# A change to a kernel

A Trainium2 kernel in raw Bass. Each change is traced through the code before it is run; then its result is given, and at the end why.

## The inputs

From the reference program:

~~~python
D_MODEL = 2048
BATCH = 1
SEQ = 256
DEPTH = 2
PLE_DIM = 256
EPS = 1e-6
RW_HEAD_DIM = 64
RW_WIDTH = D_MODEL // 4
RW_HEADS = RW_WIDTH // RW_HEAD_DIM
RW_DECAY_RANK = 32
RW_AAA_RANK = 32
RW_GATE_RANK = 96
RW_LN_EPS = 64e-5
RW_COLS = 3 * RW_WIDTH + RW_DECAY_RANK + RW_AAA_RANK + RW_GATE_RANK
GD_HEAD_DIM = 128
GD_WIDTH = 3 * D_MODEL // 8
GD_HEADS = GD_WIDTH // GD_HEAD_DIM
GD_CONV = 5
GD_CHUNK = 64
GD_COLS = 4 * GD_WIDTH + 4 * GD_HEADS
ML_V_DIM = 128
ML_QK_DIM = 64
ML_WIDTH = D_MODEL - RW_WIDTH - GD_WIDTH
ML_HEADS = ML_WIDTH // ML_V_DIM
ML_CHUNK = 64
ML_GATE_CAP = 15.0
ML_COLS = 2 * ML_HEADS * ML_QK_DIM + 2 * ML_WIDTH + 4 * ML_HEADS
N_IN = RW_COLS + GD_COLS + ML_COLS
D_FF = 11 * D_MODEL // 4
FFN_CONV = 3
kernel_name = "hybrid_rwkv7_gdn_mlstm_encoder"
~~~

The reference program's inputs, by name, type and shape:

~~~text
x: float32 [1, 256, 2048]
p: float32 [2, 1, 256, 256]
norm_mix: float32 [2, 2048]
w_in: float32 [2, 2048, 7120]
rw_shift_mu: float32 [2, 2, 1696]
rw_w0: float32 [2, 2, 512]
rw_w2: float32 [2, 2, 32, 512]
rw_a0: float32 [2, 2, 512]
rw_a2: float32 [2, 2, 32, 512]
rw_g2: float32 [2, 96, 512]
rw_k_k: float32 [2, 512]
rw_k_a: float32 [2, 512]
rw_r_k: float32 [2, 8, 64]
rw_ln_g: float32 [2, 512]
rw_ln_b: float32 [2, 512]
gd_conv_w: float32 [2, 5, 2304]
gd_a_log: float32 [2, 2, 6]
gd_dt_bias: float32 [2, 2, 6]
gd_norm_g: float32 [2, 128]
ml_i_bias: float32 [2, 2, 6]
ml_f_bias: float32 [2, 2, 6]
ml_norm_g: float32 [2, 768]
w_out: float32 [2, 2048, 2048]
norm_ffn: float32 [2, 2048]
w_up: float32 [2, 2048, 11264]
ffn_conv_w: float32 [2, 3, 11264]
ffn_conv_b: float32 [2, 11264]
w_down: float32 [2, 5632, 2048]
norm_ple: float32 [2, 2048]
w_ple_gate: float32 [2, 2048, 2048]
w_ple_proj: float32 [2, 256, 2048]
norm_final: float32 [2048]
~~~

## The kernel

This version passes the check below. Parts that the changes do not touch are left out, as marked.

~~~python
from contextlib import ExitStack
import math
import concourse.bass as bass
from concourse import mybir
from concourse.bass import ds
F32 = mybir.dt.float32
F32R = mybir.dt.float32r
BF16 = mybir.dt.bfloat16
I16 = mybir.dt.int16
ALU = mybir.AluOpType
ACT = mybir.ActivationFunctionType
AX_X = mybir.AxisListType.X
P = 128
EPS = 1e-6
RW_LN_EPS = 64e-5
ML_GATE_CAP = 15.0
KAPPA = math.exp(-0.5)
def trunk(nc, x, p, norm_mix, w_in, rw_shift_mu, rw_w0, rw_w2, rw_a0, rw_a2, rw_g2, rw_k_k, rw_k_a,
          rw_r_k, rw_ln_g, rw_ln_b, gd_conv_w, gd_a_log, gd_dt_bias, gd_norm_g, ml_i_bias, ml_f_bias,
          ml_norm_g, w_out, norm_ffn, w_up, ffn_conv_w, ffn_conv_b, w_down, norm_ple, w_ple_gate,
          w_ple_proj, norm_final, out):
    DEPTH, D, N_IN = w_in.shape
    T = x.shape[1]
    NT = T // P
    KT = D // P
    RW = rw_w0.shape[2]
    RC = RW // P
    RD, RG = rw_w2.shape[2], rw_g2.shape[1]
    GH = gd_a_log.shape[2]
    GW = GH * P
    MH = ml_i_bias.shape[2]
    MW = MH * P
    GP, MP = GH // 2, MH // 2
    TAPS, FTAPS = gd_conv_w.shape[1], ffn_conv_w.shape[1]
    FF = w_down.shape[1]
    FT = FF // P
    PLE = p.shape[3]
    assert NT == 2 and GP == MP and rw_a2.shape[2] == RD and 2 * RD <= 64 and GH % 2 == 0 and MH % 2 == 0
    RING, KS = 4, 2
    KSLOTS = KT // KS
# ... lines 41 to 44 left out
    GT_W, MT_W = GW + 4 * GH, 2 * MW + 4 * MH
    assert MT_C0 + MT_W == N_IN
    blocks = [("rw", b, RW_C0 + RW * b, [P] * RC) for b in range(3)]
# ... lines 48 to 52 left out
    NB = len(blocks)
    def width(block):
        if block[0] == "lora":
            return 2 * RD + P
        return sum(block[3]) if block[3] else (GT_W // 2 if block[0] == "gdt" else MT_W // 4)
    NO = D // 512
    NU = FT // 4
    SL_IN = 0
    SL_OUT = SL_IN + KSLOTS * NB
    SL_UP = SL_OUT + KSLOTS * NO
    SL_DOWN = SL_UP + 2 * KSLOTS * NU
    SL_PLE = SL_DOWN + NO * FT // KS
    SL = SL_PLE + KSLOTS * NO
    AHEAD = RING - 1
    def slot_width(slot):
        return width(blocks[slot // KSLOTS]) if slot < SL_OUT else 512
# ... lines 69 to 75 left out
    PT = -(-NR // P)
    with ExitStack() as ctx:
        def mono(ap, k=None):
            return ap.rearrange("p a c -> p (a c)")
        def sem(name):
            return ctx.enter_context(nc.semaphore(name))
        place = nc.sbuf_base // 32 * 32 + 32
        def at(name, shape, offset, dt=F32):
            return nc.alloc_sbuf_tensor_at(name, shape, dt, offset=offset)
        def sb(name, shape, dt=F32):
            nonlocal place
            tensor = at(name, shape, place, dt)
            place += -(-math.prod(shape[1:]) * (2 if dt == BF16 else 4) // 32) * 32
            return tensor
        H = sb("H", [P, NT, D])
# ... lines 91 to 96 left out
        UA = at("UA", [P, KT, T], u_place)
# ... lines 98 to 109 left out
        LEVELS = 7
# ... lines 111 to 135 left out
        Z = sb("Z", [P, zwords])
        scores = [sb("scores0", [P, 4, 4, P]), at("scores1", [P, 4, 4, P], sc1_place)]
        TN = [sb(f"TN{d}", [P, 4, P]) for d in range(2)]
        TT = [sb(f"TT{d}", [P, 4, P]) for d in range(2)]
        XS = [sb(f"XS{d}", [P, 4, P]) for d in range(2)]
        AR = [at(f"AR{d}", [P, NT, 2, P], sc1_place + 8192 + 2048 * d) for d in range(2)]
        KB = [at(f"KB{d}", [P, 2, T], sc1_place + 12288 + 2048 * d) for d in range(2)]
# ... lines 143 to 146 left out
        YB = sb("YB", [P, NT, D])
# ... lines 148 to 150 left out
        def zpart(n):
            nonlocal o
            o += n
            return Z[:, o - n:o]
# ... lines 155 to 165 left out
        ewg = [UA[:, 2 + 2 * j:4 + 2 * j, :] for j in range(2)]
        mln = UA[:, 6:9, :].rearrange("p k t -> p (k t)")[:, 0:MW]
        V1 = UA[:, 9:12, :].rearrange("p k t -> p (k t)")[:, 0:NT * 2 * (P + 2)]\
            .rearrange("p (j h c) -> p j h c", j=NT, h=2)
        mrow = [cs[d][0:MH, 0:T] for d in range(2)]
        mo = mono(KB[0][:, :, :]).rearrange("p (k c) -> p k c", c=P)
        msq = mono(KB[1][:, :, :]).rearrange("p (k c) -> p k c", c=P)
        uf = [XS[d][:, 2:4, :] for d in range(2)]
        S0 = [XS[d][:, 0:2, :] for d in range(2)]
        ufg = [scores[d][:, 2, 2:4, :] for d in range(2)]
        S0g = [scores[d][:, 2, 0:2, :] for d in range(2)]
        pT = XS[0][:, :, :].rearrange("p a c -> p (a c)").rearrange("p (k t) -> p k t", t=T)
        ps = [ctx.enter_context(nc.psum_tensor(f"ps{i}", [P, 512], F32)) for i in range(8)]
        NAMES = """consts masks h_in rows_in mixp_in pin_in proj_in nf_in row_free mixp_free w2_in mln_in
            landed0 landed1 landed2 landed3 hi_ready lo_ready slot_done par_turned par_ready h_ready h_chunk rms_ready rstd_ready u_ready0 u_ready1 ut_psum ut_hi ut_ready
            blk_scaled blk_evac lora_act lora_psum lora_ready gate_psum gate_ready
            rw_sq rw_ssq rw_rn rw_vt rw_vtc rw_cs rw_exp rw_cf rw_coef rw_coefc rw_ops rw_sc rw_masked rw_pv rw_rf
            inv_t1 inv_t1p inv_tn1 inv_x inv_xs inv_t inv_tn inv_tt0 inv_tt1
            rw_u rw_uf rw_state rw_s0 rw_pv2 rw_rf2 rw_u2 rw_uf2 rw_y rw_yc rw_var rw_rstd rw_done
            gd_sp gd_ln gd_gl gd_cum gd_cumc gd_exp gd_silu gd_sq gd_ssq gd_rn gd_vt gd_vtc gd_qk gd_kt gd_ktc gd_sc
            gd_gb gd_arg gd_d gd_dm gd_nt gd_rhs gd_u gd_uf gd_state gd_s0 gd_ks gd_rs gd_us gd_usc gd_y gd_yc
            gd_ss gd_rstd gd_done
            ml_x ml_tanh ml_f ml_ln ml_g ml_rt ml_rows ml_back ml_backc ml_expm ml_sig ml_in ml_sc ml_mb ml_arg ml_d
            ml_dm ml_p ml_num ml_numc ml_ss ml_rstd ml_done
            yt_psum yt_hi yt_ready up_gact up_gconv up_silu up_vact up_vconv up_done p_turned pt_ready ple_psum ple_sig
            fin_out out_done""".split()
        S = {n: sem(n) for n in NAMES}
        block = ctx.enter_context(nc.Block())
        FIRST = (0, NT - 1)
        LAST_COL = (P - 1, 0)
        LEV = LEVELS - 1
        assert LEV % 2 == 0
        def bc(ap, n):
            return ap.unsqueeze(2).to_broadcast([ap.shape[0], ap.shape[1], n])
        def bmid(ap, n):
            return ap.unsqueeze(1).to_broadcast([ap.shape[0], n, ap.shape[1]])
        w_in_v = w_in.rearrange("l (k p) n -> l p k n", p=P)
        w_out_v = w_out.rearrange("l (k p) n -> l p k n", p=P)
        w_up_v = w_up.rearrange("l (k p) n -> l p k n", p=P)
        w_down_v = w_down.rearrange("l (k p) n -> l p k n", p=P)
        w_pg_v = w_ple_gate.rearrange("l (k p) n -> l p k n", p=P)
        ROW_SRC = (("norm0", lambda L: norm_mix[L].rearrange("(c p) -> c p", p=P), KT),
# ... lines 208 to 222 left out
        def row_pieces():
            for name, src, n in ROW_SRC:
                r, done = rows[name], 0
                while done < n:
                    k = min(n - done, P - (r + done) % P)
                    yield done, (r + done) // P, (r + done) % P, k, src
                    done += k
        ROWS_TOTAL = 16 * len(list(row_pieces()))
        def mixer_params(L):
            yield lnp[:, 0, :], rw_ln_g[L].partition_broadcast(P)
            yield lnp[:, 1, :], rw_ln_b[L].partition_broadcast(P)
            yield gdn[:, :], gd_norm_g[L].partition_broadcast(P)
            for i, src in enumerate((gd_dt_bias, gd_a_log, ml_i_bias, ml_f_bias)):
                yield gpar[:, i, :], src[L].rearrange("d h -> (d h)").partition_broadcast(P)
        MIXP_TOTAL = 16 * len(list(mixer_params(0)))
        def ml_flat(d):
            return scores[d][:, :, :, :].rearrange("p a b c -> p (a b c)")[:, 0:4 * T]\
                .rearrange("p (h j t) -> p h j t", h=2, j=2)
        def ml_diag(d):
            flat = scores[d][:, :, :, :].rearrange("p a b c -> p (a b c)")
            return [flat[:, h * 2 * T:(h + 1) * 2 * T].rearrange("p (u c) -> p u c", c=P)[:, 0:4:3, :] for h in range(2)]
        def third(ap, k):
            return ap.rearrange("p (k c) -> p k c", k=k)
        def up_buf(g):
            return YB[:, 1, 4 * T * g:4 * T * (g + 1)].rearrange("p (c t) -> p c t", t=T)
        @block.sync
        def _(sp):
            for t in range(NT):
                sp.dma_start(H[:, t, :], x[0, t * P:(t + 1) * P, :]).then_inc(S["h_in"], 16)
            with sp.Fori(0, DEPTH) as L:
                base = sp.snap(L * SL)
                def load(slot, src, w, n):
                    sp.wait_ge(S["lo_ready"], n + (slot + 1))
                    sp.dma_start(ring[:, slot % RING, :, 0:w], src).then_inc(S[f"landed{slot % RING}"], 16)
# ... lines 257 to 272 left out
                for i in range(NO):
                    for k in range(KSLOTS):
                        if i == 0 and k == AHEAD:
                            sp.wait_ge(S["rw_done"], L * RC + RC)
                            sp.dma_start(mln, ml_norm_g[L].partition_broadcast(P)).then_inc(S["mln_in"], 16)
                        load(SL_OUT + KSLOTS * i + k, w_out_v[L, :, KS * k:KS * k + KS, 512 * i:512 * i + 512], 512, base)
# ... lines 279 to 302 left out
        def _(pool):
            def sel(dst, src, op, base, pattern, cm, fill=0.0):
                return pool.affine_select(out=dst, in_=src, compare_op=op, fill=fill, base=base,
                                          pattern=pattern, channel_multiplier=cm)
# ... lines 307 to 338 left out
            with pool.Fori(0, DEPTH) as L:
                with pool.Fori(0, GP) as i:
                    n = pool.snap(L * (2 * GP) + i * 2)
                    for d in range(2):
                        pool.wait_ge(S["gd_d"], n + (d + 1))
                        pool.tensor_tensor(scores[d][:, 0, :, :], scores[d][:, 0, :, :], bmid(negstrict[d][:], 4),
                                           ALU.mult)
                        pool.tensor_tensor(scores[d][:, 1, :, :], scores[d][:, 1, :, :], bmid(incl[d][:], 4),
                                           ALU.mult).then_inc(S["gd_dm"], 1)
                    for d in range(2):
                        pool.wait_ge(S["ml_d"], n + (d + 1))
# ... lines 350 to 362 left out
        def _(pe):
# ... lines 364 to 368 left out
            def mm(o_, a, b, start, stop):
                return pe.matmul(o_, a, b, start=start, stop=stop, skip_group_check=True)
            def turn(o_, a):
                n = a.shape[0]
                return pe.transpose(o_, a, ident[0:n, 0:n])
            def slot_wait(base, slot):
                pe.wait_ge(S["lo_ready"], base + (RING + slot + 1))
            def product(o_, a, b, first, last):
                mm(o_, a[0], b[0], first, False)
                mm(o_, a[0], b[1], False, False)
                return mm(o_, a[1], b[0], False, last)
            def wparts(slot, kk, lo, n):
                return tuple(w[:, slot % RING, kk, lo:lo + n] for w in (whi, wlo))
            def turn_rows(src, psum_sem):
                for g in range(4):
                    for t in range(NT):
                        if psum_sem == "ut_psum" and g % 2 == 0:
                            pe.wait_ge(S[f"u_ready{t}"], uq + (g // 2 + 1))
                        for c in range(4):
                            last = turn(ps[2 * g + t][:, c * P:(c + 1) * P], src[:, t, (4 * g + c) * P:(4 * g + c + 1) * P])
                        last.then_inc(S[psum_sem], 1)
# ... lines 390 to 406 left out
            def rw_prepare(c, n, stage):
                if stage == 0:
                    pe.wait_ge(S["rw_sq"], n + 1)
                    mm(ps[7][:, 0:T], headones[:], ch[:, 2, :], True, True).then_inc(S["rw_ssq"], 1)
                    for t in range(NT):
                        last = turn(ps[3][:, t * P:(t + 1) * P], ch[:, 0, t * P:(t + 1) * P])
                    last.then_inc(S["rw_vt"], 1)
                if stage == 1:
                    pe.wait_ge(S["rw_cf"], n + 1)
                    for t in range(NT):
                        last = mm(ps[7][:, 2 * t:2 * t + 2], ch[:, 3, t * P:(t + 1) * P], headones[:, 0:P:64], True, True)
                    last.then_inc(S["rw_coef"], 1)
            def invert_start(m2, d):
                pe.wait_ge(S["inv_t1"], m2 + (d + 1))
                for j in range(4):
                    last = turn(ps[4 * d + 1][:, j * P:(j + 1) * P], TT[d][:, j, :])
                last.then_inc(S["inv_t1p"], 1)
# ... lines 424 to 448 left out
            with pe.Fori(0, DEPTH) as L:
# ... lines 450 to 459 left out
                for i, (kind, b, c0, tiles) in enumerate(blocks):
# ... lines 461 to 463 left out
                    for k in range(KSLOTS):
# ... lines 465 to 468 left out
                        for c in range(len(tiles or ())):
                            off = 2 * RD * c if kind == "lora" else P * c
                            for kk in range(KS):
                                u = KS * k + kk
# ... lines 473 to 485 left out
                for j in range(2):
                    for c in range(RC):
# ... lines 488 to 490 left out
                        last.then_inc(S["lora_psum"], 1)
                pe.wait_ge(S["lora_ready"], L * 8 + 8)
                for t in range(NT):
                    last = mm(ps[t][:, :], zlora[0:RG, 1, t * P:(t + 1) * P], g2sb, True, True)
                last.then_inc(S["gate_psum"], 1)
                def gate_sums():
                    pe.wait_ge(S["gd_gl"], L + 1)
                    for d in range(2):
                        for t in range(NT):
                            mm(ps[7][:, 2 * GH * t + GH * d:2 * GH * t + GH * d + GH], incl[d][:],
                               gates[:, 0, t, GH * d:GH * d + GH], True, True)
                    for t in range(NT):
                        last = mm(ps[7][:, 64 + 2 * GH * t:64 + 2 * GH * (t + 1)], ones[:], gates[:, 0, t, :], True, True)
                    last.then_inc(S["gd_cum"], 1)
                def rw_pair(c, more):
                    n = pe.snap(L * RC + c)
                    n2 = pe.snap(n * 2)
                    m2 = pe.snap(L * (2 * (RC + GP)) + c * 2)
                    pe.wait_ge(S["rw_vtc"], n + 1)
                    pe.wait_ge(S["rw_coefc"], n + 1)
                    for d in range(2):
                        pe.wait_ge(S["rw_ops"], n2 + (d + 1))
                        for h in range(2):
                            for t in range(NT):
                                for j in range(2):
                                    hp = slice(64 * h, 64 * h + 64)
                                    last = mm(ps[4 * d + 2 * h + t][:, j * T:(j + 1) * T], KB[d][hp, j, t * P:(t + 1) * P],
                                              AR[d][hp, t, :, :], True, True)
                        last.then_inc(S["rw_sc"], 1)
                    for d in range(2):
                        F = FIRST[d]
                        pe.wait_ge(S["rw_masked"], n2 + (d + 1))
                        for h in range(2):
                            mm(ps[4 * d + 3][:, 64 * h:64 * h + 64], scores[d][:, 2 * h + F, 0, :],
                               Vt[:, F, 64 * h:64 * h + 64], True, True)
                        for j in range(2):
                            last = turn(ps[4 * d + 3][:, T + j * P:T + (j + 1) * P], KB[d][:, j, F * P:(F + 1) * P])
# ... lines 528 to 532 left out
                    for d in range(2):
                        F = FIRST[d]
                        pe.wait_ge(S[f"inv_tt{d}"], m2 * (LEV // 2) + LEV)
                        pe.wait_ge(S["rw_rf"], n2 + (d + 1))
                        for h in range(2):
                            last = mm(ps[4 * d][:, 64 * h:64 * h + 64], TT[d][:, 2 * h + F, :], rf[d][:, 0, 64 * h:64 * h + 64],
                                      True, True)
                        last.then_inc(S["rw_u"], 1)
                    for d in range(2):
                        F = FIRST[d]
                        pe.wait_ge(S["rw_uf"], n2 + (d + 1))
                        mm(ps[4 * d + 1][:, 0:P], KBt[d][:, 0, :], Vt[:, F, :], True, False)
                        mm(ps[4 * d + 1][:, 0:P], KBt[d][:, 1, :], uf[d][:, 0, :], False, True).then_inc(S["rw_state"], 1)
                    for d in range(2):
                        B = 1 - FIRST[d]
                        pe.wait_ge(S["rw_s0"], n2 + (d + 1))
                        mm(ps[4 * d + 2][:, 0:P], AR[d][:, B, 0, :], S0[d][:, 0, :], True, False)
                        for h in range(2):
                            last = mm(ps[4 * d + 2][:, 64 * h:64 * h + 64], scores[d][:, 2 * h + B, 0, :],
                                      Vt[:, B, 64 * h:64 * h + 64], False, h == 1)
                        last.then_inc(S["rw_pv2"], 1)
                    for d in range(2):
                        B = 1 - FIRST[d]
                        pe.wait_ge(S["rw_rf2"], n2 + (d + 1))
                        for h in range(2):
                            last = mm(ps[4 * d][:, P + 64 * h:P + 64 * h + 64], TT[d][:, 2 * h + B, :],
                                      rf[d][:, 1, 64 * h:64 * h + 64], True, True)
                        last.then_inc(S["rw_u2"], 1)
                    if more:
                        pe.wait_ge(S["rw_vtc"], n + 2)
                        pe.wait_ge(S["rw_coefc"], n + 2)
                    else:
                        pe.wait_ge(S["gd_cumc"], L + 1)
                    for d in range(2):
                        F, B = FIRST[d], 1 - FIRST[d]
                        pe.wait_ge(S["rw_uf2"], n2 + (d + 1))
                        y = ps[4 * d + 3]
                        mm(y[:, B * P:(B + 1) * P], AR[d][:, B, 1, :], S0[d][:, 0, :], True, False)
                        for t, u in ((B, 1), (F, 0)):
                            for h in range(2):
                                o_ = y[:, t * P + 64 * h:t * P + 64 * h + 64]
                                mm(o_, scores[d][:, 2 * h + t, 1, :], Vt[:, t, 64 * h:64 * h + 64], False, False)
                                last = mm(o_, scores[d][:, 2 * h + t, 3, :], uf[d][:, u, 64 * h:64 * h + 64], False, True)
                        last.then_inc(S["rw_y"], 1)
                pe.wait_ge(S["gate_ready"], L + 1)
                rw_prepare(0, pe.snap(L * RC), 0)
                rw_prepare(0, pe.snap(L * RC), 1)
                with pe.Fori(0, RC - 1) as c:
                    rw_pair(c, True)
                rw_pair(RC - 1, False)
                pe.wait_ge(S["ml_g"], L + 1)
                for j in range(2):
                    for d in range(2):
                        for t in range(NT):
                            last = turn(ps[j][0:MH, d * T + t * P:d * T + (t + 1) * P],
                                        gy[:, 0, t, 2 * MH * j + MH * d:2 * MH * j + MH * d + MH])
                last.then_inc(S["ml_rt"], 1)
                pe.wait_ge(S["ml_rows"], L + 1)
                for j, rowt in enumerate((TN[0], TT[0])):
                    rr = mono(rowt[0:MH, :, :], 4)
                    for d in range(2):
                        for t in range(NT):
                            q = (4 * j + 2 * d + t) * MH
# ... lines 596 to 628 left out
                with pe.Fori(0, GP) as i:
# ... lines 630 to 649 left out
                    for d in range(2):
                        for h in range(2):
                            for t in range(NT):
# ... lines 653 to 657 left out
                                last = mm(ps[4 * d][:, o_], lb, ident[:], False, True)
                        last.then_inc(S["gd_gb"], 1)
                    for d in range(2):
                        invert_start(m2, d)
                    pe.wait_ge(S["gd_nt"], n2 + 2)
                    pe.wait_ge(S["gd_vtc"], n + 1)
                    pe.wait_ge(S["gd_ktc"], n + 1)
                    invert(m2, lambda d, j: scores[d][:, 2, j, :], {lv: lambda lv=lv: ml_pair(n, n2, lv) for lv in (1, 2, 4)})
                    for d in range(2):
                        F = FIRST[d]
                        pe.wait_ge(S[f"inv_tt{d}"], m2 * (LEV // 2) + LEV)
                        pe.wait_ge(S["gd_rhs"], n2 + (d + 1))
                        for h in range(2):
                            last = mm(ps[4 * d][:, h * P:(h + 1) * P], TT[d][:, 2 * h + F, :], TN[d][:, 2 * h + F, :], True, True)
                        last.then_inc(S["gd_u"], 1)
                    for d in range(2):
                        F = FIRST[d]
                        pe.wait_ge(S["gd_uf"], n2 + (d + 1))
                        for h in range(2):
                            last = mm(ps[4 * d + 1][:, h * P:(h + 1) * P], XS[d][:, h, :], ufg[d][:, h, :], True, True)
                        last.then_inc(S["gd_state"], 1)
                    ml_pair(n, n2, 5)
                    for d in range(2):
                        B = 1 - FIRST[d]
                        pe.wait_ge(S["gd_s0"], n2 + (d + 1))
                        for j in range(2):
                            for h in range(2):
                                last = mm(ps[4 * d + 2][:, (2 * j + h) * P:(2 * j + h + 1) * P], AR[h][:, B, j, :],
                                          S0g[d][:, h, :], True, True)
                        last.then_inc(S["gd_ks"], 1)
                    for d in range(2):
                        B = 1 - FIRST[d]
                        pe.wait_ge(S["gd_rs"], n2 + (d + 1))
                        for h in range(2):
                            last = mm(ps[4 * d][:, (2 + h) * P:(3 + h) * P], TT[d][:, 2 * h + B, :], rf[d][:, h, :], True, True)
                        last.then_inc(S["gd_us"], 1)
                    pe.wait_ge(S["ml_numc"], n2 + 2)
                    for d in range(2):
# ... lines 696 to 698 left out
                    for d in range(2):
                        B = 1 - FIRST[d]
                        pe.wait_ge(S["gd_usc"], n2 + (d + 1))
                        for h in range(2):
                            j = 2 * h + B
                            last = mm(ps[4 * d + 3][:, j * P:(j + 1) * P], scores[d][:, 3, j, :], KBt[d][:, h, :], True, True)
                        last.then_inc(S["gd_y"], 1)
                pe.wait_ge(S["gd_done"], L * GP + GP)
                turn_rows(YB, "yt_psum")
# ... lines 708 to 727 left out
                def last_channels(i, k):
                    if i == 0 and k == (FT - 4) // KS:
                        pe.wait_ge(S["up_done"], L * NU + (NU + 1))
# ... lines 731 to 740 left out
                def before(i):
                    if i >= 2:
                        pe.wait_ge(S["h_chunk"], L * (3 * NO) + (3 * NO + i - 1))
                def after(i):
                    if i == 0:
                        pe.wait_ge(S["proj_in"], L * 16 + 16)
                    for t in range(NT):
                        for k in range(PLE // P):
                            last = mm(ps[4 * (i % 2) + 2 + t][:, :], pT[:, k, t * P:(t + 1) * P],
                                      projw[:, k, 512 * i:512 * i + 512], k == 0, k == PLE // P - 1)
                    last.then_inc(S["ple_psum"], 1)
                token_product(uhi, ulo, SL_PLE, base, KT, lambda i, t: 4 * (i % 2) + t, before, after)
        @block.scalar
        def _(act):
            act.wait_ge(S["consts"], 1)
            def a(o_, i_, f, **kw):
                return act.activation(o_, i_, f, **kw)
            def squares(n, i, junk):
                act.drain()
                act.wait_ge(S["h_chunk"], n + (i + 1))
                for t in range(NT):
                    k = NO * t + i
                    if t:
                        act.drain()
                    a(junk, H[:, t, 512 * i:512 * i + 512], ACT.Square, accum_out=ssum[:, k:k + 1])
            def rms(q):
                for t in range(NT):
                    act.drain()
                    a(small[:, 12:12 + NO], ssum[:, NO * t:NO * (t + 1)], ACT.Copy, accum_out=small[:, t:t + 1])
                act.drain()
                return a(small[:, 2:2 + NT], small[:, 0:NT], ACT.Sqrt, scale=1.0 / D, bias=epsb[:, 0:1])\
                    .then_inc(S["rms_ready"], 1)
            def normalise(q):
                act.wait_ge(S["rstd_ready"], q)
                for h in range(2):
                    cols = slice(h * D // 2, (h + 1) * D // 2)
                    a(YB[:, 1, cols], H[:, 1, cols], ACT.Copy, scale=small[:, 5:6]).then_inc(S["u_ready1"], 1)
            def rsqrt(o_, i_, scale, bias):
                a(o_, i_, ACT.Ln, scale=scale, bias=bias)
                act.drain()
                return a(o_, o_, ACT.Exp, scale=-0.5)
            def rw_prepare(n, n2, stage):
                if stage == 0:
                    act.wait_ge(S["rw_ssq"], n + 1)
                    rsqrt(ch[:, 3, :], ps[7][:, 0:T], 1.0, epsb[:, 0:1]).then_inc(S["rw_rn"], 1)
                    act.wait_ge(S["rw_vt"], n + 1)
                    a(mono(Vt[:, 2:4, :], 2), ps[3][:, 0:T], ACT.Copy).then_inc(S["rw_vtc"], 1)
                if stage in (1, 2):
                    d = stage - 1
                    act.wait_ge(S["rw_cs"], n2 + stage)
                    a(ew[d][:, 0, :], cs[d][:, :], ACT.Exp, scale=-KAPPA)
                    a(ew[d][:, 1, :], cs[d][:, :], ACT.Exp, scale=KAPPA)
                    a(ew[d][:, 2, :], ew[d][:, 2, :], ACT.Exp, scale=-KAPPA)
                    a(mid[d][:, 3:4], mid[d][:, 2:3], ACT.Exp, scale=-KAPPA).then_inc(S["rw_exp"], 1)
# ... lines 795 to 809 left out
            def split_hi(base, landed, first, end):
                for slot in range(first, min(end, SL)):
                    w = slot_width(slot)
                    act.wait_ge(S[f"landed{slot % RING}"], landed + 16 * (slot // RING + 1))
                    act.wait_ge(S["slot_done"], base + (slot + 1))
                    a(whi[:, slot % RING, :, 0:w], ring[:, slot % RING, :, 0:w], ACT.Copy).then_inc(S["hi_ready"], 1)
            def turned_hi(psum_sem, hi_sem, q8, row=None):
                for g in range(4):
                    for t in range(NT):
                        act.wait_ge(S[psum_sem], q8 + (2 * g + t + 1))
                        bank = third(ps[2 * g + t][:, :], 4)
                        if row is None:
                            last = a(uhi[:, 4 * g:4 * g + 4, t * P:(t + 1) * P], bank, ACT.Copy)
                        for c in range(4 if row is not None else 0):
                            k = 4 * g + c
                            last = a(uhi[:, k, t * P:(t + 1) * P], bank[:, c, :], ACT.Copy, scale=par[:, row + k:row + k + 1])
                        last.then_inc(S[hi_sem], 1)
            for i in range(NO - 1):
                squares(0, i, mono(XS[1][:, :, :]))
            with act.Fori(0, DEPTH) as L:
                sl = act.snap(L * SL)
                la = act.snap(L * (16 * SL // RING))
                split_hi(sl, la, 0, AHEAD)
                squares(act.snap(L * (3 * NO)), NO - 1, mono(XS[1][:, :, :]))
                rms(L * 3 + 1)
                normalise(L * 3 + 1)
                NSC = sum(b[0] in ("rw", "lora", "gdq") for b in blocks)
                act.wait_ge(S["par_ready"], L + 1)
                turned_hi("ut_psum", "ut_hi", act.snap(L * 24), rows["norm0"])
                def activated(i):
                    kind, b = blocks[i][:2]
                    if kind in ("rw", "mlq") or (kind, b) == ("mlt", 0):
                        return
                    act.wait_ge(S["blk_evac"], L * NB + (i + 1))
                    if kind == "lora":
                        a(zlora[0:RD, 0, :], zlora[0:RD, 0, :], ACT.Tanh)
                        a(zlora[0:RG, 1, :], zlora[0:RG, 1, :], ACT.Sigmoid).then_inc(S["lora_act"], 1)
                    if kind == "gdq":
                        z = zgd[:, 3 * b:3 * b + 3, :]
                        a(z, z, ACT.Silu)
                    if kind == "gdt":
                        z = zgt[:, :, GT_W // 2 * b:min(GW, GT_W // 2 * (b + 1))]
                        a(z, z, ACT.Silu).then_inc(S["gd_silu"], 1)
                    if kind == "mlt":
                        z = zmt[:, :, max(MW, MT_W // 4 * b):min(2 * MW, MT_W // 4 * (b + 1))]
                        a(z, z, ACT.Sigmoid).then_inc(S["ml_sig"], 1)
                for i, (kind, b, c0, tiles) in enumerate(blocks):
                    end = SL_IN + KSLOTS * (i + 1)
                    split_hi(sl, la, end - KSLOTS + AHEAD, end + AHEAD)
                    if i:
                        activated(i - 1)
                    if kind not in ("rw", "lora", "gdq"):
                        continue
                    act.wait_ge(S["slot_done"], sl + (RING + end))
                    for c, w in enumerate(tiles):
                        if kind == "rw":
                            sc, dst = mu_mid[:, RC * b + c:RC * b + c + 1], zrw[:, RC * b + c, :]
                        elif kind == "lora":
                            sc, dst = mu_mid[0:w, 3 * RC + c:3 * RC + c + 1], zlora[0:w, c, :]
                        else:
# ... lines 870 to 873 left out
                for j, nm in enumerate(("w0", "a0")):
                    for c in range(RC):
                        act.wait_ge(S["lora_psum"], L * 8 + (4 * j + c + 1))
                        for d in range(2):
                            col = rows[nm] + RC * d + c
                            last = a(swa[:, j, d, c, :], ps[4 * j + c][:, d * T:(d + 1) * T], ACT.Sigmoid,
                                     bias=par[:, col:col + 1])
                        last.then_inc(S["lora_ready"], 1)
                act.wait_ge(S["gate_psum"], L + 1)
                for t in range(NT):
                    last = a(sgate[:, t, :], ps[t][:, :], ACT.Copy)
                last.then_inc(S["gate_ready"], 1)
                activated(NB - 1)
                def gate_factors(lv):
# ... lines 888 to 906 left out
                def rw_pair(c, more):
                    n = act.snap(L * RC + c)
                    n2 = act.snap(n * 2)
                    m2 = act.snap(L * (2 * (RC + GP)) + c * 2)
                    t1(m2, (lambda lv: rw_prepare(n + 1, n2 + 2, lv - 2)) if more else gate_factors)
                    for src, dst, k, done in (("rw_u", uf, 0, "rw_uf"), ("rw_pv2", rf, 1, "rw_rf2"), ("rw_u2", uf, 1, "rw_uf2")):
                        for d in range(2):
                            bank = {"rw_u": ps[4 * d][:, 0:P], "rw_pv2": ps[4 * d + 2][:, 0:P], "rw_u2": ps[4 * d][:, P:2 * P]}[src]
                            act.wait_ge(S[src], n2 + (d + 1))
                            a(dst[d][:, k, :], bank, ACT.Copy).then_inc(S[done], 1)
                    act.wait_ge(S["rw_var"], n + 1)
                    rsqrt(st[:, 2, :], st[:, 1, :], 1.0 / 64, epsb[:, 1:2]).then_inc(S["rw_rstd"], 1)
                for stage in range(3):
                    rw_prepare(act.snap(L * RC), act.snap(L * (2 * RC)), stage)
# ... lines 921 to 925 left out
                def ml_pair(n2, lv):
                    if lv == 2:
                        for d in range(2):
                            act.wait_ge(S["ml_arg"], n2 + (d + 1))
                            a(ml_flat(d), ml_flat(d), ACT.Exp, scale=-1.0).then_inc(S["ml_d"], 1)
                with act.Fori(0, GP) as i:
# ... lines 932 to 945 left out
                    for d in range(2):
                        act.wait_ge(S["gd_arg"], n2 + (d + 1))
                        a(scores[d][:, 0:2, :, :], scores[d][:, 0:2, :, :], ACT.Exp).then_inc(S["gd_d"], 1)
                    t1(m2, lambda lv: ml_pair(n2, lv))
                    for src, dst, lo, done in (("gd_u", ufg, 0, "gd_uf"), ("gd_us", KBt, T, "gd_usc")):
# ... lines 951 to 1001 left out
        def _(v):
# ... lines 1003 to 1006 left out
            MUL, ADD, SUB, MAX, MIN = ALU.mult, ALU.add, ALU.subtract, ALU.max, ALU.min
            def norm(q):
                v.wait_ge(S["rms_ready"], q)
                v.reciprocal(small[:, 4:4 + NT], small[:, 2:2 + NT]).then_inc(S["rstd_ready"], 1)
                v.drain()
                for h in range(2):
                    cols = slice(h * D // 2, (h + 1) * D // 2)
                    v.tensor_scalar(YB[:, 0, cols], H[:, 0, cols], small[:, 4:5], None, MUL).then_inc(S["u_ready0"], 1)
            def split_lo(base, first, end):
                for slot in range(first, min(end, SL)):
                    w = slot_width(slot)
                    v.wait_ge(S["hi_ready"], base + (slot + 1))
                    v.tensor_tensor(wlo[:, slot % RING, :, 0:w], ring[:, slot % RING, :, 0:w],
                                    whi[:, slot % RING, :, 0:w].bitcast(F32), SUB).then_inc(S["lo_ready"], 1)
# ... lines 1021 to 1033 left out
            def add_taps(groups):
                for k in range(len(groups[0][2])):
                    for psum, z, taps in groups:
                        off, w = taps[k]
                        lo, hi = max(0, -off), T - max(0, off)
                        last = v.scalar_tensor_tensor(z[:, lo:hi], psum[:, lo + off:hi + off], w, z[:, lo:hi], MUL, ADD)
                    if k < len(groups[0][2]) - 1:
                        v.drain()
                return last
            def residual(slot0, kt, sl):
                for i in range(NO):
                    end = slot0 + kt // KS * (i + 1)
                    split_lo(sl, end - kt // KS + AHEAD, end + AHEAD)
                    v.wait_ge(S["slot_done"], sl + (RING + end))
                    for t in range(NT):
                        hh = H[:, t, 512 * i:512 * i + 512]
                        last = v.tensor_tensor(hh, hh, ps[2 * i + t][:, :], ADD)
                    last.then_inc(S["h_chunk"], 1)
                v.drain().then_inc(S["h_ready"], 1)
            def invert_start(d, nt):
                v.drain()
                v.tensor_tensor(TT[d][:, :, :], nt, bmid(lev[1 - d][:, 0, :], 4), MUL).then_inc(S["inv_t1"], 1)
# ... lines 1056 to 1068 left out
            def head_squares(fam, y, sq, st):
                v.drain()
                v.tensor_tensor(sq, y, y, MUL)
                v.drain()
                v.tensor_reduce(st[:, 1, :], sq, AX_X, ADD).then_inc(S[fam + "_ss"], 1)
            def head_out(i, n, fam, y, st, gain, gate, col):
                v.wait_ge(S[fam + "_rstd"], n + 1)
                v.tensor_tensor(y, y, bc(st[:, 2, :], P), MUL)
                v.drain()
                for h in range(2):
                    v.tensor_tensor(y[:, 2 * h:2 * h + 2, :], y[:, 2 * h:2 * h + 2, :], gain(h), MUL)
                v.drain()
                o4 = y.rearrange("p (h t) c -> p h t c", h=2)
                for t in range(NT):
                    last = v.tensor_tensor(YB[:, t, ds(i * T + col, T)].rearrange("p (h c) -> p h c", h=2), o4[:, :, t, :],
                                           gate(t), MUL)
                last.then_inc(S[fam + "_done"], 1)
            with v.Fori(0, DEPTH) as L:
# ... lines 1087 to 1100 left out
                NSC = sum(b[0] in ("rw", "lora", "gdq") for b in blocks)
                for i, (kind, b, c0, tiles) in enumerate(blocks):
# ... lines 1103 to 1105 left out
                    if kind in ("rw", "lora", "gdq"):
                        nsc += 1
                        v.wait_ge(S["blk_scaled"], L * NSC + nsc)
                        groups = []
                        for c, w in enumerate(tiles):
# ... lines 1111 to 1139 left out
                def rw_prepare(c, n, stage):
                    r_, k_, v_ = zrw[:, c, :], zrw[:, c + RC, :], zrw[:, c + 2 * RC, :]
                    def pcol(name):
                        return par[:, ds(c + rows[name], 1)]
                    if stage == 0:
                        v.tensor_copy(ch[:, 0, :], v_)
                        v.tensor_scalar(ch[:, 1, :], k_, pcol("k_k"), None, MUL)
                        v.drain()
                        v.tensor_tensor(ch[:, 2, :], ch[:, 1, :], ch[:, 1, :], MUL).then_inc(S["rw_sq"], 1)
                    if stage in (1, 2):
                        d = stage - 1
                        sw = ew[d][:, 0, :]
                        v.tensor_copy(sw, swa[:, 0, d, c, :])
                        v.drain()
                        for t in range(NT):
                            o_, i_ = cs[d][:, t * P:(t + 1) * P], sw[:, t * P:(t + 1) * P]
                            if d:
                                o_, i_ = o_[:, ::-1], i_[:, ::-1]
                            v.tensor_tensor_scan(o_, i_, i_, 0.0, ADD, ALU.bypass)
                        v.drain()
                        v.tensor_copy(mid[d][:, 0:NT], cs[d][:, P // 2 - 1 + d:T:P])
                        v.drain()
                        for t in range(NT):
                            tt = cs[d][:, t * P:(t + 1) * P]
                            v.tensor_scalar(tt, tt, mid[d][:, t:t + 1], None, SUB)
                        v.drain()
                        F = FIRST[d]
                        e = F * P + LAST_COL[d]
                        v.tensor_tensor(mid[d][:, 2:3], cs[d][:, e:e + 1], mid[d][:, 1 - F:2 - F], ADD)
                        v.tensor_tensor(ew[d][:, 2, :], cs[d][:, :], sw, SUB).then_inc(S["rw_cs"], 1)
                    if stage == 3:
                        v.wait_ge(S["rw_rn"], n + 1)
                        v.tensor_tensor(ch[:, 4, :], ch[:, 1, :], ch[:, 3, :], MUL)
                        for d in range(2):
                            v.tensor_scalar(ch[:, 5, :], swa[:, 1, d, c, :], 1.0, pcol("k_a"), SUB, MUL)
                            v.drain()
                            v.scalar_tensor_tensor(KB[d][:, 0, :], ch[:, 5, :], 1.0, k_, ADD, MUL)
                            v.tensor_tensor(KB[d][:, 1, :], ch[:, 4, :], swa[:, 1, d, c, :], MUL)
                            v.drain()
                    if stage == 4:
                        v.tensor_tensor(ch[:, 3, :], KB[0][:, 0, :], KB[1][:, 0, :], ADD)
                        v.drain()
                        v.tensor_tensor(ch[:, 3, :], ch[:, 3, :], r_, MUL)
                        v.drain()
                        v.tensor_scalar(ch[:, 3, :], ch[:, 3, :], pcol("r_k"), None, MUL).then_inc(S["rw_cf"], 1)
                    if stage == 5:
                        for d in range(2):
                            v.wait_ge(S["rw_exp"], n * 2 + (d + 1))
                            v.tensor_tensor(KB[d][:, :, :], KB[d][:, :, :], bmid(ew[d][:, 1, :], 2), MUL)
                def rw_coefficients(n):
                    v.wait_ge(S["rw_coef"], n + 1)
                    v.tensor_copy(coef[:, :, :].rearrange("p t h -> p (t h)"), ps[7][:, 0:2 * NT]).then_inc(S["rw_coefc"], 1)
                def rw_operands(c, n):
                    v.wait_ge(S["rw_vtc"], n + 1)
                    v.tensor_copy(Vt[:, 0:2, :], Vt[:, 2:4, :])
                    for d in range(2):
                        v.tensor_copy(mid[d][:, 4:5], mid[d][:, 3:4])
                        v.scalar_tensor_tensor(AR[d][:, :, 0, :], third(ch[:, 4, :], 2), -1.0, third(ew[d][:, 2, :], 2), MUL, MUL)
                        v.tensor_tensor(AR[d][:, :, 1, :], third(zrw[:, c, :], 2), third(ew[d][:, 0, :], 2), MUL)\
                            .then_inc(S["rw_ops"], 1)
                NG, NM = 2 * GH, 2 * MH
# ... lines 1201 to 1232 left out
                def rw_pair(c, more):
# ... lines 1234 to 1252 left out
                    for d in range(2):
                        v.wait_ge(S["rw_state"], n2 + (d + 1))
                        v.scalar_tensor_tensor(S0[d][:, 0, :], ps[4 * d + 1][:, 0:P], mid[d][:, 4:5], headones[:, :], MUL, MUL)\
                            .then_inc(S["rw_s0"], 1)
                    if more:
                        rw_coefficients(n + 1)
                    o2 = mono(OL[:, 0:2, :], 2)
                    v.wait_ge(S["rw_y"], n2 + 1)
                    v.tensor_copy(o2, ps[3][:, 0:T])
                    v.drain()
                    v.wait_ge(S["rw_y"], n2 + 2)
                    v.tensor_tensor(o2, o2, ps[7][:, 0:T], ADD)
                    if more:
# ... lines 1266 to 1271 left out
                    v.drain()
                    v.tensor_scalar(st[:, 0, :], st[:, 0, :], 1.0 / 64, None, MUL)
                    v.drain()
                    v.tensor_tensor(t4, h4, bc(st[:, 0, :], 64), SUB)
                    v.drain()
                    v.tensor_tensor(q4, t4, t4, MUL)
                    v.drain()
                    v.tensor_reduce(st[:, 1, :], q4, AX_X, ADD).then_inc(S["rw_var"], 1)
                    v.wait_ge(S["rw_rstd"], n + 1)
                    v.tensor_tensor(t4, t4, bc(st[:, 2, :], 64), MUL)
                    v.drain()
                    tt = OT[:, 0:2, :]
                    v.tensor_tensor(tt, tt, bmid(lnp[:, 0, ds(c * P, P)], 2), MUL)
                    v.drain()
                    v.tensor_tensor(tt, tt, bmid(lnp[:, 1, ds(c * P, P)], 2), ADD)
                    v.drain()
                    v.tensor_tensor(tt, tt, OL[:, 2:4, :], ADD)
                    v.drain()
                    v.tensor_tensor(YB[:, :, ds(c * P, P)], tt, sgate[:, :, ds(c * P, P)], MUL).then_inc(S["rw_done"], 1)
                v.wait_ge(S["gate_ready"], L + 1)
                v.wait_ge(S["mixp_in"], L * MIXP_TOTAL + MIXP_TOTAL)
                for stage in range(6):
                    rw_prepare(0, v.snap(L * RC), stage)
                rw_coefficients(v.snap(L * RC))
                rw_operands(0, v.snap(L * RC))
                v.drain()
                with v.Fori(0, RC - 1) as c:
                    rw_pair(c, True)
                rw_pair(RC - 1, False)
                v.memset(V1[:, :, :, P:P + 1], 1.0)
                gflat = gates[:, :, :, :].rearrange("p k t g -> p (k t g)").rearrange("p (a h) -> p a h", h=GH)
                v.wait_ge(S["ml_rt"], L + 1)
                lf_r, F_r, e_r, M_r, m_r = (mono(b_[0:MH, :, :], 4) for b_ in (XS[0], XS[1], TN[0], TN[1], TT[0]))
                v.tensor_copy(lf_r, ps[1][0:MH, :])
                v.drain()
                def halves(ap):
                    return ap[:, 0:T], ap[:, T:2 * T][:, ::-1]
                for o_, i_ in zip(halves(F_r), halves(lf_r)):
# ... lines 1310 to 1365 left out
                with v.Fori(0, GP) as i:
# ... lines 1367 to 1385 left out
                    for d in range(2):
                        v.wait_ge(S["gd_gb"], n2 + (d + 1))
                        for j in range(2):
                            for h in range(2):
                                for t in range(NT):
                                    u = 2 * h + t
                                    last = v.tensor_scalar(scores[d][:, j, u, :], ps[4 * d + j][:, u * P:(u + 1) * P],
                                                           gs[:, 8 + 2 * t + d, h:h + 1], 0.0, SUB, MIN)
                        last.then_inc(S["gd_arg"], 1)
                    v.wait_ge(S["gd_sc"], n + 1)
                    for d in range(2):
                        v.wait_ge(S["gd_dm"], n2 + (d + 1))
                        for h in range(2):
                            pp = ps[6 + h][:, :].rearrange("p (t j c) -> p t j c", t=2, j=2)
# ... lines 1400 to 1403 left out
                        v.tensor_tensor(scores[d][:, 2, :, :], scores[d][:, 2, :, :], bmid(ident[:, :], 4), ADD)\
                            .then_inc(S["gd_nt"], 1)
                        invert_start(d, scores[d][:, 2, :, :])
                    invert(m2, lambda lv: ml_pair(i, n, n2, {0: 0, 2: 1, 4: 3}.get(lv)))
                    v.wait_ge(S["gd_vtc"], n + 1)
                    v.wait_ge(S["gd_ktc"], n + 1)
                    for d in range(2):
                        F = FIRST[d]
# ... lines 1412 to 1416 left out
                        v.scalar_tensor_tensor(gs[:, 4 + d:8 + d:2, :], gs[:, 20 + d:24:2, :], -1.0, gs[:, 12 + d:16:2, :], MUL, MUL)\
                            .then_inc(S["gd_rhs"], 1)
                    ml_pair(i, n, n2, 4)
                    for d in range(2):
                        v.wait_ge(S["gd_state"], n2 + (d + 1))
                        v.tensor_copy(mono(S0g[d], 2), ps[4 * d + 1][:, 0:T]).then_inc(S["gd_s0"], 1)
                    ml_pair(i, n, n2, 5)
                    for d in range(2):
                        B = 1 - FIRST[d]
                        v.wait_ge(S["gd_ks"], n2 + (d + 1))
                        for h in range(2):
                            v.scalar_tensor_tensor(rf[d][:, h, :], ps[4 * d + 2][:, h * P:(h + 1) * P], gs[:, 4 + 2 * B + d, h:h + 1],
                                                   TN[d][:, 2 * h + B, :], MUL, ADD)
                            last = v.tensor_scalar(XS[d][:, 2 + h, :], ps[4 * d + 2][:, (2 + h) * P:(3 + h) * P],
                                                   gs[:, 12 + 2 * B + d, h:h + 1], None, MUL)
                        last.then_inc(S["gd_rs"], 1)
                    v.drain()
                    v.tensor_tensor(mo, mo, msq, ADD)
# ... lines 1435 to 1437 left out
                    for d in range(2):
                        v.wait_ge(S["gd_y"], n2 + (d + 1))
                        if d == 0:
                            v.tensor_copy(mono(OL, 4), ps[3][:, :])
# ... lines 1442 to 1499 left out
_INS = ["x", "p", "norm_mix", "w_in", "rw_shift_mu", "rw_w0", "rw_w2", "rw_a0", "rw_a2", "rw_g2", "rw_k_k", "rw_k_a",
# ... lines 1501 to 1503 left out
def kernel(**inputs):
# ... lines 1505 to 1510 left out
    for name in _INS:
        a = _np.ascontiguousarray(inputs[name])
        arrays[f"in_{name}_dram"] = a
        args.append(nc.dram_tensor(f"in_{name}_dram", a.shape, _mybir.dt.from_np(a.dtype), kind="ExternalInput").ap())
    shape = _np.asarray(inputs["x"]).shape
    args.append(nc.dram_tensor("out_0_dram", shape, _mybir.dt.float32, kind="ExternalOutput").ap())
# ... lines 1517 to 1520 left out
~~~

## The check

Each version is built for the chip and then run in the instruction-level simulator with its race detector on. The run must end, and the outputs must be finite and agree with the reference within bounds. A version can fail by a data race, a semaphore race, a deadlock, NaN or inf, wrong values, a read of memory that it has not written, or a refusal by the build. The simulator fills memory that was never written with NaN and refuses most reads of bytes that still belong to an earlier tile. The race detector takes semaphore waits and drains, with what follows from them, as order. Queue order serves between TensorE's matmuls and transposes, except in the row-tile case below; on another engine it does not order a compute instruction's write after an earlier compute instruction's read, whatever the distance. It also counts as data races, when nothing orders them, two engines on one PSUM bank and 32-partition quadrant, reads included; two matmuls from different row tiles of one tiling mode into one bank and quadrant; and two Pool instructions in which different Q7 cores both read or both write the same 16 partitions, the cores being counted from each operand's start partition. A wait on an engine's compute instruction covers its earlier compute instructions. Most reads of SBUF or PSUM bytes last written under another tensor's name are refused, padding included.

## Change 1, to the kernel above

~~~diff
--- before.py
+++ after.py
@@ -181,9 +181,9 @@
             blk_scaled blk_evac lora_act lora_psum lora_ready gate_psum gate_ready
             rw_sq rw_ssq rw_rn rw_vt rw_vtc rw_cs rw_exp rw_cf rw_coef rw_coefc rw_ops rw_sc rw_masked rw_pv rw_rf
             inv_t1 inv_t1p inv_tn1 inv_x inv_xs inv_t inv_tn inv_tt0 inv_tt1
-            rw_u rw_uf rw_state rw_s0 rw_pv2 rw_rf2 rw_u2 rw_uf2 rw_y rw_yc rw_var rw_rstd rw_done
+            rw_u rw_uf rw_state rw_s0 rw_pv2 rw_rf2 rw_u2 rw_uf2 rw_y rw_var rw_rstd rw_done
             gd_sp gd_ln gd_gl gd_cum gd_cumc gd_exp gd_silu gd_sq gd_ssq gd_rn gd_vt gd_vtc gd_qk gd_kt gd_ktc gd_sc
-            gd_gb gd_arg gd_d gd_dm gd_nt gd_rhs gd_u gd_uf gd_state gd_s0 gd_ks gd_rs gd_us gd_usc gd_y gd_yc
+            gd_gb gd_arg gd_d gd_dm gd_nt gd_rhs gd_u gd_uf gd_state gd_s0 gd_ks gd_rs gd_us gd_usc gd_y
             gd_ss gd_rstd gd_done
             ml_x ml_tanh ml_f ml_ln ml_g ml_rt ml_rows ml_back ml_backc ml_expm ml_sig ml_in ml_sc ml_mb ml_arg ml_d
             ml_dm ml_p ml_num ml_numc ml_ss ml_rstd ml_done
@@ -506,6 +506,7 @@
                     n = pe.snap(L * RC + c)
                     n2 = pe.snap(n * 2)
                     m2 = pe.snap(L * (2 * (RC + GP)) + c * 2)
+                    pe.wait_ge(S["gate_ready"], L + 1)
                     pe.wait_ge(S["rw_vtc"], n + 1)
                     pe.wait_ge(S["rw_coefc"], n + 1)
                     for d in range(2):
@@ -574,7 +575,6 @@
                                 mm(o_, scores[d][:, 2 * h + t, 1, :], Vt[:, t, 64 * h:64 * h + 64], False, False)
                                 last = mm(o_, scores[d][:, 2 * h + t, 3, :], uf[d][:, u, 64 * h:64 * h + 64], False, True)
                         last.then_inc(S["rw_y"], 1)
-                pe.wait_ge(S["gate_ready"], L + 1)
                 rw_prepare(0, pe.snap(L * RC), 0)
                 rw_prepare(0, pe.snap(L * RC), 1)
                 with pe.Fori(0, RC - 1) as c:
@@ -833,7 +833,6 @@
                 squares(act.snap(L * (3 * NO)), NO - 1, mono(XS[1][:, :, :]))
                 rms(L * 3 + 1)
                 normalise(L * 3 + 1)
-                NSC = sum(b[0] in ("rw", "lora", "gdq") for b in blocks)
                 act.wait_ge(S["par_ready"], L + 1)
                 turned_hi("ut_psum", "ut_hi", act.snap(L * 24), rows["norm0"])
                 def activated(i):
@@ -1287,8 +1286,9 @@
                     v.drain()
                     v.tensor_tensor(tt, tt, OL[:, 2:4, :], ADD)
                     v.drain()
+                    v.wait_ge(S["gate_ready"], L + 1)
                     v.tensor_tensor(YB[:, :, ds(c * P, P)], tt, sgate[:, :, ds(c * P, P)], MUL).then_inc(S["rw_done"], 1)
-                v.wait_ge(S["gate_ready"], L + 1)
+                v.wait_ge(S["gate_psum"], L + 1)
                 v.wait_ge(S["mixp_in"], L * MIXP_TOTAL + MIXP_TOTAL)
                 for stage in range(6):
                     rw_prepare(0, v.snap(L * RC), stage)
~~~

### Trace

1. Hunks in order.
   - The `NAMES` string loses `rw_yc` and `gd_yc`.
   - PE `rw_pair` gains `pe.wait_ge(S["gate_ready"], L + 1)` at its head.
   - PE loses the same wait before `rw_prepare(0, ..., 0)`, which touches banks 7 and 3.
   - ACT loses its local `NSC`.
   - Vector gains a `gate_ready` wait before the `sgate` multiply in `rw_pair`. Before its six `rw_prepare` stages, the `gate_ready` wait becomes `gate_psum`.

2. Sizes: RW_WIDTH 512 gives RC = 4. GW is 768 and GH is 6, so GP = 3. NT = 2 and T = 256.

3. Names. Do printed lines use `rw_yc` or `gd_yc`? None increments or waits on either. Vector reads `ps[3]` and `ps[7]` after `rw_y` with no increment on a `yc` name. The gated tail after `gd_y` is partly left out (1442 on), so an unseen use cannot be excluded; nothing printed needs one. ACT's `NSC` has no printed reader: its waits use `L * NB + (i + 1)`, and Vector keeps its own `NSC` for `blk_scaled`. Lines 870 to 873 and other ACT parts are left out.

4. PE without the early wait. The order is: lora matmuls with `lora_psum`; `pe.wait_ge(S["lora_ready"], L * 8 + 8)`; gate matmuls into `ps[0]` and `ps[1]` with `gate_psum`; then `rw_prepare(0)`, writing `ps[7][:, 0:T]` and `ps[3]`. Could ACT still be reading banks 3 or 7? ACT's lora reads use `ps[4 * j + c]`, banks 0 to 7, with eight increments per layer. L=0 needs 8 and L=1 needs 16, so every sigmoid read has ended. The remaining ACT reads are `ps[0]` and `ps[1]`, which are different banks. The K=32 lora matmuls and `rw_prepare`'s K=128 writes meet in banks 3 and 7 across the `lora_ready` wait, which orders them.

5. Stage 1 on PE rewrites `ps[7]` columns 0 to 3 after `rw_cf`. Vector increments that only after `v.wait_ge(S["rw_rn"], n + 1)`, which ACT raises after reading `ps[7]`. The `Vt` copy of `ps[3]` raises `rw_vtc`, awaited at the head of `rw_pair`. Both edges survive.

6. First PE write into banks 0 and 1 after the gate: the score matmuls in `rw_pair`, `ps[4 * d + 2 * h + t]`, d=0, h=0. The new wait sits above them. For c=0 it needs L+1, which ACT posts after both `sgate` copies; for c=1, 2 and the unrolled 3 it is already met. `Fori(0, RC - 1)` is nested in L, and `snap(L * RC + c)` there already uses L, so the expression is available.

7. Vector under `gate_psum`. Which ACT work does `gate_ready` cover that `gate_psum` does not? Stages 1, 2 and 3 read `swa`, written by the sigmoids before `lora_ready`. PE waited for all eight before the gate matmuls, so `gate_psum` carries that order, along with all older ACT work. The difference is just the two `sgate` copies: reads of `ps[0:2]`, writes of `sgate`.

8. Does Vector touch those bytes early? Its stages write `ch`, `ew`, `cs`, `mid`, `KB`, and then `Vt`, `AR`, `coef`; the PSUM read is `ps[7]` after `rw_coef`. The `sgate` allocation is left out. An overlap with one of these would already destroy `sgate` in the passing version, where the copies finish first and `sgate` is consumed at every pair's end. So such an overlap is ruled out by the data flow.

9. Could these stages overwrite inputs of the gate product, `zlora` or `g2sb`, too early? `gate_psum` is attached to the last gate matmul. The Trainium skill's TensorE page says matmuls complete in program order, so both reads are finished.

10. Consumption of `sgate`. Vector now waits `gate_ready >= L + 1` directly before the multiply: `v.drain()`, wait, multiply. The drain still covers the write of `tt`. At c=0, L=0 the value needed is 1, at L=1 it is 2; one increment per layer supplies it. ACT's overwrite in the next layer is not made earlier, since ACT's waits did not move.

11. Semaphore race or deadlock? `gate_psum` has one PE increment per layer and now two waiters, ACT and Vector, at L+1; no clear is printed. PE's last wait before it is `lora_ready`, and Vector's old wait here for `gate_ready` already needed `gate_psum`, so Vector's wait closes no cycle. ACT posts `gate_ready` after `gate_psum` alone, before its `rw_prepare`, so the moved waits depend on nothing later.

12. Third parties: SP loads `mln` after `rw_done` of all four pairs, and each is posted after the gate wait, so its order still includes the copies. ACT's `rw_prepare` follows its own copies in program order and uses banks 7 and 3.

13. Weighing: no fault follows from printed lines. The riskiest new access is PE writing banks 3 and 7 while ACT still evacuates the gate; `lora_ready` at `L * 8 + 8` plus disjoint banks closes it. For `sgate`, the wait before the multiply closes the read. A hidden use of a removed name is the residual risk. The forecast is a pass.

Verdict before the run: it passes the check (chance of passing: 93 in 100).

### Result

The version passed the check.

## Why change 1 passed

A near version failed with a data race:

~~~text
RaceCondition: Single-core race (core 0)
WRITE(YB_110) without proper synchronization with prior op READ(YB_110) which is PE instruction #2455, but this WRITE is only synchronized with PE instructions through #2453.
Prior Instruction I-5868 :  PE Matmult out=[dt.float32@ps1_set:[[512, 128], [1, 512]]] in=[dt.float32@YB_110_set+2560:[[4096, 96], [1, 512]], dt.float32@Z_90_set+3456:[[14432, 96], [1, 128]]] start_tensor_calc=True stop_tensor_calc=True tile_size=(128, 128) tile_position=(0, 0)  update:S[gate_psum]++1
Current Instruction I-13479 : DVE TensorCopy out=[dt.float32@YB_110_set+2560:[[4096, 128], [1, 256]]] in=[dt.float32@UA_55_set:[[4096, 128], [1, 256]]] 
~~~

From that version to this one:

~~~diff
--- before.py
+++ after.py
@@ -1289,5 +1289,5 @@
                     v.wait_ge(S["gate_ready"], L + 1)
                     v.tensor_tensor(YB[:, :, ds(c * P, P)], tt, sgate[:, :, ds(c * P, P)], MUL).then_inc(S["rw_done"], 1)
-                v.wait_ge(S["lora_ready"], L * 8 + 8)
+                v.wait_ge(S["gate_psum"], L + 1)
                 v.wait_ge(S["mixp_in"], L * MIXP_TOTAL + MIXP_TOTAL)
                 for stage in range(6):
~~~

The easiest place to break is the wait before Vector's first `rw_prepare` stages. The two gate matmuls, `mm(ps[t][:, :], zlora[0:RG, 1, t * P:(t + 1) * P], g2sb, True, True)`, still read `g2sb` when `lora_ready` is complete, and those stages reuse its bytes.

The near version waited only for `lora_ready` at `L * 8 + 8`. Its message pairs PE instruction #2455 with DVE I-13479. The PE read covers 96 partitions by 512 elements at `YB_110_set+2560`, writes `ps1` and updates `gate_psum`: it is the `t = 1` gate matmul, and `g2sb` is the `YB` operand. The DVE write is a 256-element `TensorCopy` to the same offset, likely the copy into `sw`: its source starts at offset 0 of `UA`, which fits `swa[:, 0, 0, 0, :]` and not `zrw[:, 8, :]`, the source of the copy into `ch[:, 0, :]`. The placements of `swa` and `ew` are not printed. Vector was ordered only through #2453.

Here `v.wait_ge(S["gate_psum"], L + 1)` waits for the increment attached to that last matmul. By the message and the check's rule, a wait on it covers both reads. The wait drops only ACT's two `sgate` copies, and the new `gate_ready` wait before the `sgate` multiply restores them. On PE, `lora_ready` covers the sigmoid reads of all eight banks before banks 3 and 7 are rewritten, and `gate_ready` at the head of `rw_pair` precedes the score matmuls into banks 0 and 1.

On a chip. No chip run of this version is shown, and a pass in the simulator leaves that open.

The trace in hindsight. The forecast was right. Step 9 decided it: it asked whether Vector's stages overwrite `zlora` or `g2sb` too early and closed the question with `gate_psum` on the last gate matmul. The near run confirms that the overlap with `g2sb` exists. Step 13 ranks PE's writes to banks 3 and 7 as the riskiest access; the near run points to step 9's place instead. Step 8 inferred the unprinted placement of `sgate` from data flow, and step 3 left a hidden use of `rw_yc`, `gd_yc` or ACT's `NSC` open. The pass settles both for the simulator. Recounted: RC = 4, GH = 6, GP = 3, eight `lora_ready` increments per layer, trips 0 to 2 and then pair 3.

To carry over. When a wait on a consumer's evacuation is weakened, check that the new wait still covers the producer's operand reads, since later stages may reuse those bytes under other views, and put the dropped wait before the first real use of the evacuated data.
